# A change to a kernel

A Trainium2 kernel in Tile for eight cores. Each change is traced through the code before it is run; then its result is given, and at the end why.

## The inputs

From the reference program:

~~~python
D_MODEL = 1024
BATCH = 1
SEQ = 512
DEPTH = 1
HEAD_DIM = 64
NSA_HEADS = 8
NSA_KV_GROUPS = 2
NSA_REP = NSA_HEADS // NSA_KV_GROUPS
SB_HEADS = 8
CMP_BLOCK = 32
CMP_STRIDE = 16
CMP_HIDDEN = 2 * HEAD_DIM
SEL_BLOCK = 64
SEL_TOPK = 8
WINDOW = 512
Q_BLOCK = 128
SEL_Q_CHUNK = 64
D_FF = -(-8 * D_MODEL // (3 * 256)) * 256
RMS_EPS = 1e-6
NEG_INF = -1e30
FORCE_PRIORITY = 1e4
ATTN_SCALE = 1.0 / math.sqrt(HEAD_DIM)
NSA_Q_DIM = NSA_HEADS * HEAD_DIM
NSA_KV_DIM = 6 * NSA_KV_GROUPS * HEAD_DIM
NSA_GATE_DIM = 3 * NSA_HEADS
SB_QKV_DIM = 3 * SB_HEADS * HEAD_DIM
MERGE_DIM = 2 * D_MODEL
D_IN = NSA_Q_DIM + NSA_KV_DIM + NSA_GATE_DIM + SB_QKV_DIM + MERGE_DIM
IN_SPLITS = (NSA_Q_DIM, NSA_Q_DIM + NSA_KV_DIM, NSA_Q_DIM + NSA_KV_DIM + NSA_GATE_DIM,
             NSA_Q_DIM + NSA_KV_DIM + NSA_GATE_DIM + SB_QKV_DIM)
kernel_name = "hybrid_nsa_stickbreaking_gated_block"
_drawn_inputs = setup_float32
def setup_float32(seed: int = 0) -> dict:
    key = jax.random.key(0)
    ks = jax.random.split(key, 20)
    def dense(k, shape, fan_in):
        return jax.random.normal(k, shape, jnp.float32) * (fan_in ** -0.5)
    def gain(k, shape):
        return 1.0 + 0.05 * jax.random.normal(k, shape, jnp.float32)
    L = DEPTH
    cmp_in = CMP_BLOCK * HEAD_DIM
    return {
        "x": jax.random.normal(ks[0], (BATCH, SEQ, D_MODEL), jnp.float32),
        "c": jax.random.normal(ks[1], (BATCH, D_MODEL), jnp.float32),
        "w_ada": dense(ks[2], (L, D_MODEL, 6 * D_MODEL), D_MODEL),
        "b_ada": 0.02 * jax.random.normal(ks[3], (L, 6 * D_MODEL), jnp.float32),
        "norm_mix_g": gain(ks[4], (L, D_MODEL)),
        "w_in": dense(ks[5], (L, D_MODEL, D_IN), D_MODEL),
        "cmp_pos_k": 0.02 * jax.random.normal(ks[6], (L, CMP_BLOCK, HEAD_DIM), jnp.float32),
        "cmp_w1_k": dense(ks[7], (L, cmp_in, CMP_HIDDEN), cmp_in),
        "cmp_w2_k": dense(ks[8], (L, CMP_HIDDEN, HEAD_DIM), CMP_HIDDEN),
        "cmp_pos_v": 0.02 * jax.random.normal(ks[9], (L, CMP_BLOCK, HEAD_DIM), jnp.float32),
        "cmp_w1_v": dense(ks[10], (L, cmp_in, CMP_HIDDEN), cmp_in),
        "cmp_w2_v": dense(ks[11], (L, CMP_HIDDEN, HEAD_DIM), CMP_HIDDEN),
        "w_proj_a": dense(ks[12], (L, NSA_Q_DIM, D_MODEL), NSA_Q_DIM),
        "w_proj_b": dense(ks[13], (L, SB_HEADS * HEAD_DIM, D_MODEL), SB_HEADS * HEAD_DIM),
        "w_out": dense(ks[14], (L, D_MODEL, D_MODEL), D_MODEL),
        "norm_ffn_g": gain(ks[15], (L, D_MODEL)),
        "w_ffn_gate": dense(ks[16], (L, D_MODEL, D_FF), D_MODEL),
        "w_ffn_up": dense(ks[17], (L, D_MODEL, D_FF), D_MODEL),
        "w_ffn_down": dense(ks[18], (L, D_FF, D_MODEL), D_FF),
        "norm_final_g": gain(ks[19], (D_MODEL,)),
    }
def setup_float32(seed=0):
    import zlib
    import numpy as np
    out = dict(_drawn_inputs(seed))
    spreads = {}
    factors = {'cmp_pos_k': 174.793, 'cmp_pos_v': 28.519}
    for name, (base, spread) in spreads.items():
        noise = np.random.default_rng([zlib.crc32(name.encode()), seed]).standard_normal(out[name].shape)
        drawn = base * np.exp(spread * noise) if base else spread * noise
        out[name] = __import__('jax').numpy.asarray(drawn.astype(out[name].dtype))
    for name, factor in factors.items():
        out[name] = (out[name] * factor).astype(out[name].dtype)
    return out
def setup_inputs():
    return {k: jnp.asarray(v).astype(jnp.bfloat16) for k, v in setup_float32(0).items()}
~~~

## The kernel

This version passes the check below.

~~~python
import numpy as np
import ml_dtypes
import concourse.bass as bass
from concourse import mybir
BF = mybir.dt.bfloat16
F32 = mybir.dt.float32
ACT = mybir.ActivationFunctionType
ALU = mybir.AluOpType
AX = mybir.AxisListType
ET = mybir.EngineType
AFTER = mybir.DependencyInfo(mybir.DependencyClass.Sync, mybir.DependencyReason.DATA)
GROUPS = [list(range(8))]
NEG = -1e30
CORES = ("core_a", "core_b", "hbm")
def input_shard_spec():
    return {
        "c": (None, CORES),
        "w_ada": (None, CORES, None),
        "w_ffn_gate": (None, None, CORES),
        "w_ffn_up": (None, None, CORES),
        "w_ffn_down": (None, CORES, None),
    }
def _tables():
    p = np.arange(128)[:, None]
    f = np.arange(128)[None, :]
    causal = np.where(f <= p, 0.0, NEG).astype(np.float32)
    strict = np.where(p < f, 0.0, NEG).astype(np.float32)
    ntri = -(p >= f).astype(np.float32)
    t = p[:, :, None] + 128 * np.arange(4)[None, :, None]
    end = 16 * np.arange(31)[None, None, :] + 31
    cmask = np.where(t >= end, 0.0, NEG).reshape(128, 124).astype(np.float32)
    rowok = (t[:, :, 0] >= 31).astype(np.float32)
    const = np.concatenate([causal, strict, ntri, cmask, rowok], 1)
    slope = 2.0 ** -(np.arange(8) + 1.0)
    rows = np.concatenate([np.arange(512) - 256.0, 16 * np.arange(31) + 31 - 256.0, [0.0]])
    alibi = slope[:, None] * rows[None, :]
    par = np.arange(8)[:, None, None] % 2 == np.arange(2)[None, None, :]
    par = np.broadcast_to(par, (8, 128, 2)).astype(np.float32)
    return const.astype(ml_dtypes.bfloat16), alibi.astype(ml_dtypes.bfloat16), par
def kernel(tc, ins, outs):
    nc = tc.nc
    const_np, alibi_np, par_np = _tables()
    const_d = nc.inline_tensor(const_np, name="const_tab")
    alibi_d = nc.inline_tensor(alibi_np, name="alibi_tab")
    par_d = nc.inline_tensor(par_np, name="par_tab")
    with tc.sbuf_pool(name="sb", bufs=1) as sb, tc.sbuf_pool(name="wk", bufs=3) as wk, tc.psum_pool(
        name="ps", bufs=8
    ) as pp, tc.manual_schedule(engines={ET.PE, ET.Activation, ET.SP}):
        _body(tc, ins, outs, const_d, alibi_d, par_d, sb, wk, pp)
def _body(tc, ins, outs, const_d, alibi_d, par_d, sb, wk, pp):
    nc = tc.nc
    V, S, T, G = nc.vector, nc.scalar, nc.tensor, nc.gpsimd
    ld = nc.sync.dma_start
    def ps(shape, dt=F32):
        return pp.tile(shape, dt, name="ps", tag="ps")
    def T_(shape, dt, name, tag=None):
        return sb.tile(shape, dt, name=name, tag=tag or name)
    ccol = T_([128, 1], BF, "ccol")
    ld(out=ccol[:], in_=ins["c"][0].unsqueeze(1))
    wa = T_([128, 6144], BF, "wa")
    ld(out=wa[:, 0:2048], in_=ins["w_ada"][0, :, 0:2048])
    x_sb = T_([128, 4, 1024], BF, "x_sb")
    for i in range(4):
        ld(out=x_sb[:, i, :], in_=ins["x"][0, i * 128:(i + 1) * 128, :])
    rows = T_([72, 128], BF, "rows")
    S.dma_start(out=rows[0:48, :], in_=ins["b_ada"][0].rearrange("(k p) -> k p", p=128))
    S.dma_start(out=rows[48:56, :], in_=ins["norm_mix_g"][0].rearrange("(k p) -> k p", p=128))
    w2 = T_([128, 2, 64], BF, "w2")
    posr = T_([32, 128], BF, "posr")
    const = T_([128, 512], BF, "const")
    R = T_([128, 8, 576], BF, "R")
    causal = const[:, 0:128]
    strict = const[:, 128:256]
    ntri = const[:, 256:384]
    cmask = const[:, 384:508]
    rowok = const[:, 508:512]
    onesb = T_([128, 128], BF, "onesb")
    G.memset(onesb[:], 1.0)
    ident_t = T_([128, 128], BF, "ident")
    G.affine_select(
        ident_t[:], onesb[:], pattern=[[1, 128]], compare_op=ALU.is_equal, fill=0.0, base=0, channel_multiplier=-1
    )
    ident = ident_t[:]
    nones = T_([128, 128], BF, "nones")
    G.memset(nones[:], -1.0)
    zer = T_([128, 64], BF, "zer")
    G.memset(zer[:], 0.0)
    eps = T_([128, 1], F32, "eps")
    V.memset(eps[:], 1e-6)
    half = T_([128, 4], F32, "half")
    V.memset(half[:], -0.5)
    qa = T_([65, 512], BF, "qa")
    V.memset(qa[64:65, :], 1.0)
    V.memset(R[:, 0:2, 512:528], 0.0)
    cth = T_([128, 1], F32, "cth")
    S.activation(cth[:], ccol[:], ACT.Tanh, scale=0.5)
    csi = T_([128, 1], F32, "csi")
    V.scalar_tensor_tensor(csi[:], cth[:], 1.0, ccol[:], op0=ALU.add, op1=ALU.mult)
    csb = T_([128, 1], BF, "csb")
    V.tensor_scalar_mul(csb[:], csi[:], 0.5)
    def mod_partial(t0, n, name):
        mp = ps([128, n])
        for j in range(n):
            T.matmul(mp[:, j:j + 1], lhsT=wa[:, (t0 + j) * 128:(t0 + j + 1) * 128], rhs=csb[:], start=True, stop=True)
        m = T_([128, n], F32, name + "m")
        return m, V.tensor_copy(m[:], mp[:])
    def share(cc, q, M, m):
        inc = cc.remote_dma_broadcast_einops(M[:], m[:], remote_sem=cc.sems[q], repeat="R p f -> S p R f")
        cc.wait_inc(cc.sems[q], inc, acquire=[M[:]])
    def mod_sum(M, t0, n, name):
        o = T_([128, n], F32, name)
        V.tensor_reduce(o[:], M[:].rearrange("p r f -> p f r"), axis=AX.X, op=ALU.add)
        V.tensor_tensor(o[:], o[:], bcol[:, t0:t0 + n], op=ALU.add)
        return o
    warm = ps([128, 512])
    def keep_warm(n, warm=warm):
        for _ in range(n):
            T.matmul(warm[:], lhsT=onesb[:], rhs=wa[:, 0:512], start=True, stop=True)
    M1g = T_([128, 8, 16], F32, "M1g")
    ms = T_([128, 4], F32, "ms")
    rstd = T_([128, 4], F32, "rstd")
    xn = T_([128, 4, 1024], BF, "xn")
    dum = T_([128, 1], F32, "dum")
    hT = T_([128, 8, 512], BF, "hT")
    gs1 = T_([128, 8], F32, "gs1")
    bcol = T_([128, 56], F32, "bcol")
    cps = ps([128, 56], BF)
    ptt = [ps([128, 2, 512], BF) for _ in range(3)] + [ps([128, 512], BF) for _ in range(2)]
    pts = [ptt[k // 2][:, k % 2, :] for k in range(6)] + [ptt[3][:], ptt[4][:]]
    cc0 = tc.collective(replica_groups=GROUPS, shared_outs=[M1g[:]], sems=1)
    with tc.manual_schedule(engines={ET.DVE, ET.Pool}), cc0 as cc:
        m1, m1c = mod_partial(0, 16, "M1")
        inc = cc.remote_dma_broadcast_einops(M1g[:], m1[:], remote_sem=cc.sems[0], repeat="R p f -> S p R f")
        pid = nc.sync.partition_id()
        W_in = ins["w_in"][0].rearrange("(k p) n -> p k n", p=128)
        wT = T_([128, 8, 576], BF, "wT")
        wV = T_([128, 8, 67], BF, "wV")
        def win(dst, off, n):
            return ld(out=dst, in_=W_in[:, :, bass.ds(off, n)])
        SBO = 1304
        kc = T_([65, 32], BF, "kc")
        par = T_([128, 2], F32, "par")
        def ld_pos(j):
            n = "kv"[j]
            ld(out=posr[16 * j:16 * j + 16, :], in_=ins["cmp_pos_" + n][0].rearrange("(k l) d -> k (l d)", l=2))
            return ld(out=w2[:, j], in_=ins["cmp_w2_" + n][0])
        tc.add_manual_dep(win(wT[:, :, 0:128], pid * 128 + 512, 128).ins, m1c.ins.name, AFTER)
        ld_pos(0)
        win(wT[:, :, 128:192], pid * 64, 64)
        ld_pos(1)
        win(wT[:, :, 192:256], pid * 64 + SBO, 64)
        ld(out=par[:], in_=par_d[bass.ds(pid, 1)].rearrange("o p e -> (o p) e"))
        win(wT[:, :, 256:320], pid * 64 + SBO + 512, 64)
        ld(out=R[64:65, 2, 0:512], in_=alibi_d[bass.ds(pid, 1), 0:512])
        ld(out=R[64:65, 4, 0:512], in_=alibi_d[bass.ds(pid, 1), 0:512])
        win(wV[:, :, 0:64], pid * 64 + SBO + 1024, 64)
        win(wV[:, :, 64:67], pid * 3 + 1280, 3)
        ld(out=const[:], in_=const_d[:, :])
        ld(out=kc[64:65, :], in_=alibi_d[bass.ds(pid, 1), 512:544])
        ld(out=rows[56:64, :], in_=ins["norm_ffn_g"][0].rearrange("(k p) -> k p", p=128))
        ld(out=rows[64:72, :], in_=ins["norm_final_g"].rearrange("(k p) -> k p", p=128))
        w1 = T_([128, 2, 16, 128], BF, "w1")
        def ld_w1(j, after=None):
            d = ld(out=w1[:, j], in_=ins["cmp_w1_" + "kv"[j]][0].rearrange("(k p) n -> p k n", p=128))
            if after is not None:
                tc.add_manual_dep(d.ins, after.ins.name, AFTER)
        ld_w1(0)
        win(wT[:, :, 320:576], pid * 256 + 2840, 256)
        T.transpose(cps[:], rows[0:56, :], ident[0:56, 0:56])
        V.tensor_copy(bcol[:], cps[:])
        def stat(i):
            junk = wk.tile([128, 1024], BF, name="junk", bufs=2)
            if i != 3:
                S.activation(junk[:], x_sb[:, i, :], ACT.Square, scale=1.0 / 32, accum_out=ms[:, i:i + 1])
            else:
                V.scalar_tensor_tensor(
                    junk[:], x_sb[:, i, :], 1.0 / 1024, x_sb[:, i, :], op0=ALU.mult, op1=ALU.mult,
                    accum_out=ms[:, i:i + 1],
                )
            G.tensor_scalar_add(ms[:, i:i + 1], ms[:, i:i + 1], 1e-6)
            G.tensor_tensor(rstd[:, i:i + 1], ms[:, i:i + 1], half[:, 0:1], op=ALU.pow)
        def norm(i):
            V.tensor_scalar_mul(xn[:, i, :], x_sb[:, i, :], rstd[:, i:i + 1])
            for k in range(8):
                T.transpose(pts[k][:, i * 128:(i + 1) * 128], xn[:, i, k * 128:(k + 1) * 128], ident)
        keep_warm(6)
        stat(0)
        stat(1)
        norm(0)
        stat(2)
        stat(3)
        keep_warm(2)
        norm(1)
        cc.wait_inc(cc.sems[0], inc, acquire=[M1g[:]])
        M1 = mod_sum(M1g, 0, 16, "M1")
        V.scalar_tensor_tensor(gs1[:], M1[:, 8:16], 1.0, bcol[:, 48:56], op0=ALU.add, op1=ALU.mult)
        norm(2)
        norm(3)
        for k in range(8):
            if k in (2, 3, 7):
                S.activation(hT[:, k, :], pts[k], ACT.Identity, scale=gs1[:, k:k + 1], bias=M1[:, k:k + 1])
            else:
                V.tensor_scalar(hT[:, k, :], pts[k], gs1[:, k:k + 1], M1[:, k:k + 1], op0=ALU.mult, op1=ALU.add)
        S.activation(dum[:], eps[:], ACT.Softplus)
    OT = [T_([128, 8, 4, 32], BF, f"OT{h}") for h in range(2)]
    M2g = T_([128, 8, 32], F32, "M2g")
    gcol = T_([128, 16], F32, "gcol")
    xoT = T_([128, 8, 64], F32, "xoT")
    HA = [T_([128, n, 8, 32], BF, f"HA{n}") for n in (2, 6)]
    HB = T_([128, 8, 8, 32], BF, "HB")
    Rin = R[0:64, :, 0:512]
    shared = [Rin, M2g[:], OT[0][:], OT[1][:], HA[0][:], HA[1][:], HB[:]]
    with tc.collective(replica_groups=GROUPS, shared_outs=shared, sems=8) as cc:
        def send(q, out, in_, **kw):
            inc = cc.remote_dma_broadcast_einops(out, in_, remote_sem=cc.sems[q], **kw)
            cc.wait_inc(cc.sems[q], inc, acquire=[out])
        def projT(c0, n=128, r0=0):
            o = ps([128, 512])
            for k in range(8):
                T.matmul(o[r0:r0 + n, :], lhsT=wT[:, k, c0:c0 + n], rhs=hT[:, k, :], start=(k == 0), stop=(k == 7))
            return o
        kv = T_([64, 8, 512], BF, "kv", tag="x_sb")
        o = projT(0)
        with tc.manual_schedule(engines={ET.DVE}):
            V.tensor_copy(kv[:, 0, :], o[0:64, :])
            S.copy(kv[:, 4, :], o[64:128, :])
            for g in (0, 4):
                for r in range(1, 4):
                    last = V.tensor_copy(kv[:, g + r, :], kv[:, g, :])
        ld_w1(1, last)
        wp = T_([128, 2, 4, 1024], BF, "wp")
        for hh in range(2):
            for a, nm in enumerate(("w_proj_a", "w_proj_b")):
                ld(
                    out=wp[:, a, 2 * hh:2 * hh + 2],
                    in_=ins[nm][0, 256 * hh:256 * hh + 256].rearrange("(m p) n -> p m n", p=128),
                )
        ld(out=wa[:, 2048:6144], in_=ins["w_ada"][0, :, 2048:6144])
        xo = T_([64, 1024], BF, "xo")
        for h in range(2):
            ld(out=xo[32 * h:32 * h + 32, :], in_=ins["x"][0, bass.ds(pid * 32 + 256 * h, 32), :])
        wo = T_([128, 8, 1024], BF, "wo")
        wgu = T_([128, 2, 8, 352], BF, "wgu")
        wd = T_([128, 3, 1024], BF, "wd")
        def after(insts, gate):
            for d in insts:
                tc.add_manual_dep(d.ins, gate.ins.name, AFTER)
        def ld_wo(kk):
            return ld(
                out=wo[:, 2 * kk:2 * kk + 2],
                in_=ins["w_out"][0, 256 * kk:256 * kk + 256].rearrange("(k p) n -> p k n", p=128),
            )
        ld_wo(0)
        ld_wo(1)
        def ld_ffn(hh, wi, gate):
            w = ins[("w_ffn_gate", "w_ffn_up")[wi]][0, 512 * hh:512 * hh + 512]
            after([ld(out=wgu[:, wi, 4 * hh:4 * hh + 4], in_=w.rearrange("(k p) n -> p k n", p=128))], gate)
        def ld_wd(gate):
            after([
                ld(out=wd[:, 0:2], in_=ins["w_ffn_down"][0, 0:256].rearrange("(k p) n -> p k n", p=128)),
                ld(out=wd[0:96, 2], in_=ins["w_ffn_down"][0, 256:352]),
            ], gate)
        send(3, Rin, kv[:], rearrange="R p S t -> S p R t")
        guard = tc.manual_schedule(engines={ET.DVE})
        guard.__enter__()
        sbq = T_([128, 512], BF, "sbq")
        sbk = T_([128, 512], BF, "sbk")
        o = projT(128)
        S.activation(sbq[64:128, :], o[64:128, :], ACT.Copy, scale=0.125)
        V.tensor_scalar_mul(qa[0:64, :], o[0:64, :], 0.125)
        pc = ps([128, 32], BF)
        T.transpose(pc[:], posr[:], ident[0:32, 0:32])
        for j in range(2):
            V.tensor_copy(R[:, j, 528:560:2], pc[:, 16 * j:16 * j + 16])
        G.tensor_copy(R[64:128, 0, 0:511], R[0:64, 0, 1:512])
        V.tensor_copy(R[64:128, 1, 0:511], R[0:64, 1, 1:512])
        o = projT(256, 64, 64)
        S.copy(sbk[64:128, :], o[64:128, :])
        vtok = T_([128, 4, 3, 128], BF, "vtok")
        gat = T_([128, 4, 3], F32, "gat")
        vps = ps([128, 4, 67])
        for i in range(4):
            for k in range(8):
                T.matmul(
                    vps[:, i, :], lhsT=hT[:, k, i * 128:(i + 1) * 128], rhs=wV[:, k, :], start=(k == 0), stop=(k == 7)
                )
        for e in range(2):
            V.tensor_scalar_mul(vtok[:, :, 2, 64 * e:64 * e + 64], vps[:, :, 0:64], par[:, e:e + 1])
        gin = T_([128, 4, 3], F32, "gin")
        V.tensor_copy(gin[:], vps[:, :, 64:67])
        sp = T_([128, 4, 512], BF, "sp")
        aT = T_([128, 4, 512], BF, "aT")
        def sb_logits(z, j, stop):
            q0 = 128 * j
            T.matmul(z[:, q0:], lhsT=sbk[64:128, q0:q0 + 128], rhs=sbq[64:128, q0:], start=True, stop=False)
            T.matmul(z[:, q0:q0 + 128], lhsT=ident, rhs=strict, start=False, stop=stop)
        for j in (3, 2, 1, 0):
            q0 = 128 * j
            z = ps([128, 512])
            sb_logits(z, j, True)
            S.activation(sp[:, j, q0:], z[:, q0:], ACT.Softplus)
        S.activation(gat[:], gin[:], ACT.Tanh, scale=0.5)
        hid = ps([128, 2, 34])
        def hidden(j):
            for l in range(16):
                T.matmul(
                    hid[:, j, :], lhsT=w1[:, j, l, :], rhs=R[:, j, 2 * l:2 * l + 529:16], start=(l == 0), stop=(l == 15)
                )
        hidden(0)
        vT = ps([128, 4, 2, 64], BF)
        for i in range(4):
            for b in range(2):
                T.transpose(vT[:, i, b, :], R[0:64, 3 + 2 * b, i * 128:(i + 1) * 128], ident[0:64, 0:64])
        V.tensor_scalar_mul(vtok[:, :, 0:2, 0:64], vT[:], par[:, 0:1])
        S.activation(vtok[:, :, 0:2, 64:128], vT[:], ACT.Copy, scale=par[:, 1:2])
        po = [ps([128, 2, 256]) for _ in range(2)]
        begun = set()
        def pv(h, a, q0, q1, lhsT, rhs, stop=False):
            T.matmul(
                po[h][:, a, q0 - 256 * h:q1 - 256 * h], lhsT=lhsT, rhs=rhs, start=h not in begun, stop=stop,
                skip_group_check=True,
            )
            begun.add(h)
        def sb_L(j):
            q0 = 128 * j
            L = ps([128, 512])
            sb_logits(L, j, False)
            T.matmul(L[:, q0:], lhsT=ntri, rhs=sp[:, j, q0:], start=False, stop=(j == 3))
            for jj in range(j + 1, 4):
                T.matmul(L[:, 128 * jj:], lhsT=nones[:], rhs=sp[:, jj, 128 * jj:], start=False, stop=(jj == 3))
            S.activation(aT[:, j, q0:], L[:, q0:], ACT.Exp)
        def sb_pv(h):
            for j in range(2 + 2 * h):
                q0 = max(128 * j, 256 * h)
                pv(h, 1, q0, 256 * h + 256, vtok[:, j, 2, :], aT[:, j, q0:256 * h + 256])
        tiles = [(b, i) for i in (3, 2, 1, 0) for b in range(2)]
        nmx = T_([128, 2, 4], F32, "nmx")
        den = T_([128, 2, 4], F32, "den")
        rec = T_([128, 2, 4], F32, "rec")
        pbuf, xbuf = {}, {}
        def att_s(t):
            b, i = tiles[t]
            n = 128 * (i + 1)
            s = ps([128, 512])
            T.matmul(s[:, 0:n], lhsT=qa[:, i * 128:(i + 1) * 128], rhs=R[0:65, 2 + 2 * b, 0:n], start=True, stop=False)
            T.matmul(s[:, n - 128:n], lhsT=ident, rhs=causal, start=False, stop=True)
            V.tensor_reduce(nmx[:, b, i:i + 1], s[:, 0:n], axis=AX.X, op=ALU.max, negate=True)
            p = wk.tile([128, 512], BF, name="p", bufs=5)
            S.activation(p[:, 0:n], s[:, 0:n], ACT.Exp, bias=nmx[:, b, i:i + 1], accum_out=den[:, b, i:i + 1])
            pbuf[t] = p
        def att_n(t):
            b, i = tiles[t]
            n = 128 * (i + 1)
            p = pbuf[t]
            V.reciprocal(rec[:, b, i:i + 1], den[:, b, i:i + 1])
            V.tensor_scalar(
                p[:, 0:n], p[:, 0:n], rec[:, b, i:i + 1], gat[:, i, 1 + b:2 + b], op0=ALU.mult, op1=ALU.mult
            )
        def att_t(t):
            b, i = tiles[t]
            pt = ps([128, 512], BF)
            for j in range(i + 1):
                T.transpose(pt[:, j * 128:(j + 1) * 128], pbuf[t][:, j * 128:(j + 1) * 128], ident)
            x = wk.tile([128, 512], BF, name="pT", bufs=5)
            V.tensor_copy(x[:, 0:128 * (i + 1)], pt[:, 0:128 * (i + 1)])
            xbuf[t] = x
        def att_p(t):
            b, i = tiles[t]
            for j in range(i + 1):
                pv(
                    i // 2, 0, i * 128, (i + 1) * 128, vtok[:, j, b, :], xbuf[t][:, j * 128:(j + 1) * 128]
                )
        oT = [T_([128, 4, 256], BF, f"oT{h}") for h in range(2)]
        mps = {}
        def merge(h, m):
            if m == 0:
                mps[h] = ps([128, 2, 256])
            for k in range(8):
                T.matmul(
                    mps[h][:, m], lhsT=wT[:, k, 320 + 128 * m:448 + 128 * m], rhs=hT[:, k, 256 * h:256 * h + 256],
                    start=(m == 0 and k == 0), stop=(k == 7), skip_group_check=True,
                )
            if m == 1:
                S.activation(oT[h][:, 2:4], mps[h][:], ACT.Tanh, scale=0.5)
        sbuf_ = {}
        def late_s(i):
            n = 128 * (i + 1)
            s = ps([128, 2, n])
            for b in range(2):
                T.matmul(
                    s[:, b], lhsT=qa[:, i * 128:(i + 1) * 128], rhs=R[0:65, 2 + 2 * b, 0:n], start=(b == 0), stop=False,
                    skip_group_check=True,
                )
                T.matmul(s[:, b, n - 128:n], lhsT=ident, rhs=causal, start=False, stop=True, skip_group_check=True)
            sbuf_[i] = s
        def late_r(i):
            n = 128 * (i + 1)
            s = sbuf_[i]
            V.tensor_reduce(nmx[:, :, i], s[:], axis=AX.X, op=ALU.max, negate=True)
            p = wk.tile([128, 2, n], BF, name=f"lp{i}", bufs=1)
            for b in range(2):
                S.activation(p[:, b], s[:, b], ACT.Exp, bias=nmx[:, b, i:i + 1], accum_out=den[:, b, i:i + 1])
            pbuf[8 + i] = p
        def late_n(i):
            V.reciprocal(rec[:, :, i], den[:, :, i])
            for b in range(2):
                p = pbuf[8 + i][:, b]
                V.tensor_scalar(p, p, rec[:, b, i:i + 1], gat[:, i, 1 + b:2 + b], op0=ALU.mult, op1=ALU.mult)
        def late_t(i):
            pt = ps([128, 2, i + 1, 128], BF)
            for b in range(2):
                for j in range(i + 1):
                    T.transpose(pt[:, b, j], pbuf[8 + i][:, b, j * 128:(j + 1) * 128], ident)
            x = wk.tile([128, 2, i + 1, 128], BF, name=f"lx{i}", bufs=1)
            V.tensor_copy(x[:], pt[:])
            xbuf[8 + i] = x
        def late_p(i):
            for b in range(2):
                for j in range(i + 1):
                    pv(0, 0, i * 128, (i + 1) * 128, vtok[:, j, b, :], xbuf[8 + i][:, b, j])
        sb_L(3)
        att_s(0)
        sb_L(2)
        hidden(1)
        hx = T_([128, 2, 31], F32, "hx")
        pb = T_([128, 2], F32, "pb")
        V.tensor_copy(pb[:], hid[:, :, 33])
        for j in range(2):
            V.tensor_scalar_add(hx[:, j, :], hid[:, j, 0:31], pb[:, j:j + 1])
        hu = T_([128, 2, 31], F32, "hu")
        G.tensor_tensor(hu[:], hx[:], hx[:], op=ALU.mult)
        G.tensor_scalar(hu[:], hu[:], 0.044715, 1.0, op0=ALU.mult, op1=ALU.add)
        G.tensor_tensor(hu[:], hu[:], hx[:], op=ALU.mult)
        att_s(1)
        V.tensor_scalar(gat[:], gat[:], 0.5, 0.5, op0=ALU.mult, op1=ALU.add)
        V.tensor_tensor(gat[:, :, 0], gat[:, :, 0], rowok, op=ALU.mult)
        sb_L(1)
        att_n(0)
        sb_L(0)
        att_t(0)
        S.activation(hu[:], hu[:], ACT.Tanh, scale=0.7978845608028654)
        V.scalar_tensor_tensor(hu[:], hu[:], 1.0, hx[:], op0=ALU.add, op1=ALU.mult)
        hg = T_([128, 2, 31], BF, "hg")
        V.tensor_scalar_mul(hg[:], hu[:], 0.5)
        att_s(2)
        att_n(1)
        merge(1, 0)
        att_t(1)
        kcp = ps([128, 31])
        T.matmul(kcp[0:64, :], lhsT=w2[:, 0, :], rhs=hg[:, 0, :], start=True, stop=True)
        V.tensor_copy(kc[0:64, 0:31], kcp[0:64, :])
        vcp = ps([128, 64])
        T.matmul(vcp[0:31, :], lhsT=hg[:, 1, :], rhs=w2[:, 1, :], start=True, stop=True)
        vc = T_([31, 128], BF, "vc")
        for e in range(2):
            V.tensor_scalar_mul(vc[:, 64 * e:64 * e + 64], vcp[0:31, :], par[0:31, e:e + 1])
        att_n(2)
        att_p(0)
        merge(1, 1)
        sc = ps([128, 4, 31])
        T.matmul(
            sc[:].rearrange("p a b -> p (a b)"), lhsT=ident, rhs=cmask, start=True, stop=False, skip_group_check=True
        )
        for i in range(4):
            T.matmul(
                sc[:, i, :], lhsT=qa[:, i * 128:(i + 1) * 128], rhs=kc[:, 0:31], start=False, stop=(i == 3),
                skip_group_check=True,
            )
        cmx = T_([128, 4], F32, "cmx")
        att_t(2)
        V.tensor_reduce(cmx[:], sc[:], axis=AX.X, op=ALU.max)
        cs = T_([128, 4, 31], F32, "cs")
        V.tensor_tensor(cs[:], sc[:], cmx[:].unsqueeze(2).to_broadcast([128, 4, 31]), op=ALU.subtract)
        S.activation(cs[:], cs[:], ACT.Exp)
        att_s(3)
        att_p(1)
        cden = T_([128, 4], F32, "cden")
        V.tensor_reduce(cden[:], cs[:], axis=AX.X, op=ALU.add)
        V.reciprocal(cden[:], cden[:])
        V.tensor_tensor(cden[:], cden[:], gat[:, :, 0], op=ALU.mult)
        cp = T_([128, 4, 31], BF, "cp")
        V.tensor_tensor(cp[:], cs[:], cden[:].unsqueeze(2).to_broadcast([128, 4, 31]), op=ALU.mult)
        att_n(3)
        sb_pv(1)
        merge(0, 0)
        att_p(2)
        cpt = ps([32, 512], BF)
        for i in range(4):
            T.transpose(cpt[0:31, i * 128:(i + 1) * 128], cp[:, i, :], ident)
        att_t(3)
        cpT = T_([31, 512], BF, "cpT")
        V.tensor_copy(cpT[:], cpt[0:31, :])
        V.tensor_copy(oT[1][:, 1], po[1][:, 1])
        late_s(1)
        late_s(0)
        att_p(3)
        OP = [T_([128, 4, 2, 32], BF, f"OP{h}") for h in range(2)]
        def pair_heads(h):
            ot = OT[h][:, :, 0:2, :].rearrange("p (m e) a t -> p m e a t", e=2)
            V.tensor_tensor(OP[h][:], ot[:, :, 0], ot[:, :, 1], op=ALU.add)
        def att_out(h):
            pv(h, 0, 256 * h, 256 * h + 256, vc[:], cpT[:, 256 * h:256 * h + 256], stop=True)
            gate = V.tensor_copy(oT[h][:, 0], po[h][:, 0])
            send(2 if h else 4, OT[h][:], oT[h][:], rearrange="R p a (S t) -> S p R a t")
            return gate
        gate = att_out(1)
        after([ld_wo(2)], gate)
        late_r(1)
        late_r(0)
        merge(0, 1)
        m2, gate = mod_partial(16, 32, "M2")
        after([ld_wo(3)], gate)
        ld_ffn(0, 0, gate)
        send(0, M2g[:], m2[:], repeat="R p f -> S p R f")
        gfull = ps([128, 72], BF)
        T.transpose(gfull[:], rows[:, :], ident[0:72, 0:72])
        V.tensor_copy(gcol[:], gfull[:, 56:72])
        xop = ps([128, 8, 64], BF)
        for k in range(8):
            T.transpose(xop[:, k, :], xo[:, k * 128:(k + 1) * 128], ident[0:64, 0:64])
        S.copy(xoT[:], xop[:])
        late_n(1)
        late_n(0)
        sb_pv(0)
        V.tensor_copy(oT[0][:, 1], po[0][:, 1])
        S.activation(dum[:], eps[:], ACT.Sqrt)
        late_t(1)
        late_t(0)
        late_p(1)
        late_p(0)
        pair_heads(1)
        gate = att_out(0)
        for hh, wi in ((0, 1), (1, 0), (1, 1)):
            ld_ffn(hh, wi, gate)
        yT = [T_([128, 8, 32], BF, f"yT{h}") for h in range(2)]
        x1 = [T_([128, 8, 32], F32, f"x1{h}") for h in range(2)]
        def col(v, n, w=32):
            return v.unsqueeze(2).to_broadcast([128, n, w])
        ybuf = {}
        def y_mm(h, ch):
            y = ps([128, 2, 4, 32])
            for c4 in range(4):
                c = 4 * ch + c4
                for a in range(2):
                    for m in range(4):
                        T.matmul(
                            y[:, a, c4, :], lhsT=wp[:, a, m, c * 128:(c + 1) * 128], rhs=OP[h][:, m, a, :],
                            start=(m == 0), stop=(m == 3),
                        )
            ybuf[h, ch] = y
        def y_ev(h, ch):
            y0 = wk.tile([128, 2, 4, 32], F32, name="y0", bufs=2)
            for a in range(2):
                r = 4 * a + 2 * ch
                V.scalar_tensor_tensor(
                    y0[:, a].rearrange("p (r m) t -> p r m t", m=2), OT[h][:, r:r + 2, 2:4, :], 1.0,
                    ybuf[h, ch][:, a].rearrange("p (r m) t -> p r m t", m=2), op0=ALU.add, op1=ALU.mult,
                )
            V.tensor_tensor(yT[h][:, 4 * ch:4 * ch + 4], y0[:, 0], y0[:, 1], op=ALU.add)
        px = {}
        def w_out(h, kh):
            if kh == 0:
                px[h] = ps([128, 8, 32])
            for k in range(4 * kh, 4 * kh + 4):
                for c in range(8):
                    T.matmul(
                        px[h][:, c, :], lhsT=wo[:, k, c * 128:(c + 1) * 128], rhs=yT[h][:, k, :],
                        start=(k == 0 and c == 0), stop=(k == 7), skip_group_check=True,
                    )
        sq, xs = {}, {}
        def x1_part(h):
            V.tensor_tensor(x1[h][:], px[h][:], col(g1h[:], 8), op=ALU.mult)
            V.tensor_tensor(x1[h][:], x1[h][:], xoT[:, :, 32 * h:32 * h + 32], op=ALU.add)
            sq[h] = wk.tile([128, 8, 32], BF, name="sq", bufs=2)
            S.activation(sq[h][:], x1[h][:], ACT.Square, scale=1.0 / 32)
            xs[h] = wk.tile([128, 8, 32], F32, name="xs", bufs=2)
            G.tensor_tensor(xs[h][:], x1[h][:], col(gs2[:], 8), op=ALU.mult)
        rsb = {}
        def h2_stat(h):
            pm = ps([128, 32])
            for c in range(8):
                T.matmul(pm[:], lhsT=onesb[:], rhs=sq[h][:, c, :], start=(c == 0), stop=(c == 7))
            rsb[h] = wk.tile([128, 32], F32, name="rs", bufs=2)
            S.activation(rsb[h][:], pm[:], ACT.Sqrt, bias=eps[:])
            V.reciprocal(rsb[h][:], rsb[h][:])
        def h2_mul(h):
            out = []
            for q, (k0, n) in enumerate(((0, 2), (2, 6))):
                cs_ = slice(k0, k0 + n)
                h2 = wk.tile([128, n, 32], BF, name=f"h2{q}", bufs=2)
                V.tensor_tensor(
                    xs[h][:, cs_], xs[h][:, cs_], rsb[h][:].unsqueeze(1).to_broadcast([128, n, 32]), op=ALU.mult
                )
                gate = V.tensor_tensor(h2[:], xs[h][:, cs_], col(M2[:, 8 + k0:8 + k0 + n], n), op=ALU.add)
                dst = HA[q][:] if h else HB[:, cs_]
                out.append(cc.remote_dma_broadcast_einops(
                    dst, h2[:], remote_sem=cc.sems[5 + q if h else 7], repeat="R p k t -> S p k R t"
                ))
            if h:
                for q in range(2):
                    cc.wait_inc(cc.sems[5 + q], out[q], acquire=[HA[q][:]])
            else:
                cc.wait_inc(cc.sems[7], out[0] + out[1], acquire=[HB[:]])
            return gate
        y_mm(1, 0)
        y_ev(1, 0)
        y_mm(1, 1)
        y_ev(1, 1)
        M2 = mod_sum(M2g, 16, 32, "M2")
        g1h = T_([128, 8], F32, "g1h")
        V.tensor_scalar_mul(g1h[:], M2[:, 0:8], 0.5)
        gs2 = T_([128, 8], F32, "gs2")
        V.scalar_tensor_tensor(gs2[:], M2[:, 16:24], 1.0, gcol[:, 0:8], op0=ALU.add, op1=ALU.mult)
        w_out(1, 0)
        w_out(1, 1)
        pair_heads(0)
        x1_part(1)
        y_mm(0, 0)
        y_ev(0, 0)
        h2_stat(1)
        gate = h2_mul(1)
        ld_wd(gate)
        y_mm(0, 1)
        y_ev(0, 1)
        w_out(0, 0)
        w_out(0, 1)
        x1_part(0)
        guard.__exit__(None, None, None)
        act = [T_([128, 3, 256], BF, f"act{h}", tag=("w1", "xn")[h]) for h in range(2)]
        def hk(h, k):
            if h:
                return HA[0][:, k] if k < 2 else HA[1][:, k - 2]
            return HB[:, k]
        def gate_up(h, f, o, k):
            for wi in range(2):
                T.matmul(
                    o[:, wi, :], lhsT=wgu[:, wi, k, f * 128:f * 128 + 128], rhs=hk(h, k),
                    start=(k == 0 and wi == 0), stop=(k == 7), skip_group_check=True,
                )
        def act_f(h, f, o):
            sg = wk.tile([128, 256], F32, name="sg", bufs=2)
            S.activation(sg[:], o[:, 0, :], ACT.Silu)
            V.tensor_tensor(act[h][:, f, :], sg[:], o[:, 1, :], op=ALU.mult)
        def up_half(h, hook0, hook1):
            o = ps([128, 2, 256])
            t2 = ps([128, 2, 2, 96])
            for k in range(8):
                gate_up(h, 0, o, k)
                for i in range(2):
                    T.matmul(
                        t2[:, i], lhsT=hk(h, k)[:, 4 * i:4 * i + 4, :], rhs=wgu[:, :, k, 256:352],
                        start=(k == 0 and i == 0), stop=(k == 7), skip_group_check=True,
                    )
                hook0(k)
            a2 = wk.tile([128, 2, 96], BF, name="a2", bufs=2)
            sg = wk.tile([128, 2, 96], F32, name="sg2", bufs=2)
            S.activation(sg[:], t2[:, :, 0, :], ACT.Silu)
            V.tensor_tensor(a2[:], sg[:], t2[:, :, 1, :], op=ALU.mult)
            act_f(h, 0, o)
            o = ps([128, 2, 256])
            for k in range(8):
                gate_up(h, 1, o, k)
                hook1(k)
                if k == 6:
                    a2t = ps([96, 2, 128], BF)
                    for i in range(2):
                        T.transpose(a2t[:, i, :], a2[:, i, :], ident)
                    V.tensor_copy(act[h][0:96, 2, :], a2t[:].rearrange("p a b -> p (a b)"))
            act_f(h, 1, o)
            if h == 0:
                S.activation(dum[:], eps[:], ACT.Sqrt)
        def hook_hb(k):
            if k == 3:
                h2_stat(0)
                h2_mul(0)
                S.activation(dum[:], eps[:], ACT.Silu)
        up_half(1, hook_hb, lambda k: None)
    F = [[T_([128, 8, 2, 32], BF, f"F{h}{q}") for q in range(4)] for h in range(2)]
    O = [T_([32, 8, 1024], BF, f"O{h}", tag=("wp", "wo")[h]) for h in range(2)]
    shared = [t[:] for t in F[0] + F[1] + O]
    with tc.collective(replica_groups=GROUPS, shared_outs=shared, sems=5) as cc:
        def down_half(h):
            oos = {}
            def down(q, fs):
                if q not in oos:
                    oos[q] = ps([128, 2, 256])
                for f in fs:
                    n = 128 if f < 2 else 96
                    for c2 in range(2):
                        c = 2 * q + c2
                        T.matmul(
                            oos[q][:, c2, :], lhsT=wd[0:n, f, c * 128:(c + 1) * 128], rhs=act[h][0:n, f, :],
                            start=(f == 0 and c2 == 0), stop=(f == 1), skip_group_check=True,
                        )
            down(0, (0, 2))
            down(1, (0, 2))
            incs = []
            for q in range(4):
                down(q, (0, 2, 1) if q > 1 else (1,))
                fo = wk.tile([128, 2, 256], BF, name=f"fo{q}", bufs=1)
                if q % 2:
                    last = S.copy(fo[:], oos[q][:])
                else:
                    V.tensor_copy(fo[:], oos[q][:])
                sem = 0 if h else (2 if q == 3 else 1)
                incs.append(cc.remote_dma_broadcast_einops(
                    F[h][q][:], fo[:], remote_sem=cc.sems[sem], rearrange="R p c (S t) -> S p R c t"
                ))
            if h:
                cc.wait_inc(cc.sems[0], sum(incs), acquire=[t[:] for t in F[h]])
            else:
                cc.wait_inc(cc.sems[1], sum(incs[0:3]), acquire=[t[:] for t in F[h][0:3]])
                cc.wait_inc(cc.sems[2], incs[3], acquire=[F[h][3][:]])
            return last
        x2 = [T_([128, 8, 32], F32, f"x2{h}") for h in range(2)]
        sq2 = [T_([128, 8, 32], BF, f"sq2{h}") for h in range(2)]
        xg = [T_([128, 8, 32], BF, f"xg{h}") for h in range(2)]
        fin = {}
        def tail_sum(h, qs):
            if h not in fin:
                fin[h] = ps([128, 4, 2, 32])
            for q in qs:
                for R_ in range(8):
                    T.matmul(
                        fin[h][:, q], lhsT=ident, rhs=F[h][q][:, R_, :, :],
                        start=(q == 0 and R_ == 0), stop=(R_ == 7), skip_group_check=True,
                    )
        def tail_x2(h, c, n):
            cs_ = slice(c, c + n)
            sm = fin[h][:].rearrange("p q c t -> p (q c) t")
            V.tensor_tensor(x2[h][:, cs_], sm[:, cs_], col(M2[:, 24 + c:24 + c + n], n), op=ALU.mult)
            V.tensor_tensor(x2[h][:, cs_], x2[h][:, cs_], x1[h][:, cs_], op=ALU.add)
            S.activation(sq2[h][:, cs_], x2[h][:, cs_], ACT.Square, scale=1.0 / 32)
            V.tensor_tensor(xg[h][:, cs_], x2[h][:, cs_], col(gcol[:, 8 + c:8 + c + n], n), op=ALU.mult)
        stat = {}
        def tail_stat(h, c0, n):
            if c0 == 0:
                stat[h] = (ps([32, 1]), [ps([32, 512], BF) for _ in range(2)])
            pf, pt = stat[h]
            for c in range(c0, c0 + n):
                T.matmul(pf[:], lhsT=sq2[h][:, c, :], rhs=onesb[:, 0:1], start=(c == 0), stop=(c == 7))
            for c in range(c0, c0 + n):
                T.transpose(pt[c // 4][:, (c % 4) * 128:(c % 4 + 1) * 128], xg[h][:, c, :], ident)
        def tail_out(h):
            pf, pt = stat[h]
            frs = wk.tile([32, 1], F32, name="frs", bufs=2)
            fr2 = wk.tile([32, 1], F32, name="fr2", bufs=2)
            if h:
                V.tensor_scalar_add(frs[:], pf[:], 1e-6)
                G.tensor_tensor(fr2[:], frs[:], half[0:32, 0:1], op=ALU.pow)
            else:
                S.activation(frs[:], pf[:], ACT.Sqrt, bias=eps[0:32])
                V.reciprocal(fr2[:], frs[:])
            os_ = T_([32, 1024], BF, f"os{h}")
            V.tensor_scalar_mul(os_[:, 0:512], pt[0][:], fr2[:])
            S.activation(os_[:, 512:1024], pt[1][:], ACT.Copy, scale=fr2[:])
            inc = cc.remote_dma_broadcast_einops(O[h][:], os_[:], remote_sem=cc.sems[3 + h], repeat="R p f -> S p R f")
            cc.wait_inc(cc.sems[3 + h], inc, acquire=[O[h][:]])
        def store(h):
            return ld(out=outs[0][0, 256 * h:256 * h + 256].rearrange("(r t) d -> t r d", t=32), in_=O[h][:])
        down_half(1)
        def hook0(k):
            if k == 5:
                tail_sum(1, range(4))
                tail_x2(1, 0, 8)
        def hook1(k):
            if k == 1:
                tail_stat(1, 0, 8)
                tail_out(1)
        up_half(0, hook0, hook1)
        after([store(1)], down_half(0))
        tail_sum(0, range(3))
        tail_x2(0, 0, 6)
        tail_sum(0, (3,))
        tail_stat(0, 0, 6)
        tail_x2(0, 6, 2)
        tail_stat(0, 6, 2)
        tail_out(0)
        store(0)
~~~

## The check

Each version is built for the chip and then run in the instruction-level simulator with its race detector on. The run must end, and the outputs must be finite and agree with the reference within bounds. A version can fail by a data race, a semaphore race, a deadlock, NaN or inf, wrong values, a read of memory that it has not written, or a refusal by the build. The simulator fills memory that was never written with NaN and refuses most reads of bytes that still belong to an earlier tile. Tile gives a tile its slot at its first write; tiles of one tag take their slots in the order in which the code first writes them, while other ready work may be reordered; a deadlock over slots is found when the kernel is built.

## Change 1, to the kernel above

~~~diff
--- before.py
+++ after.py
@@ -2,6 +2,7 @@
 import ml_dtypes
 import concourse.bass as bass
 from concourse import mybir
+from concourse.replica_groups import get_cc_xor_peer_info
 BF = mybir.dt.bfloat16
 F32 = mybir.dt.float32
 ACT = mybir.ActivationFunctionType
@@ -751,11 +752,28 @@
             else:
                 S.activation(frs[:], pf[:], ACT.Sqrt, bias=eps[0:32])
                 V.reciprocal(fr2[:], frs[:])
-            os_ = T_([32, 1024], BF, f"os{h}")
+            os_ = O[h][:, 0, :] if h == 0 else T_([32, 1024], BF, "os1")[:]
             V.tensor_scalar_mul(os_[:, 0:512], pt[0][:], fr2[:])
             S.activation(os_[:, 512:1024], pt[1][:], ACT.Copy, scale=fr2[:])
-            inc = cc.remote_dma_broadcast_einops(O[h][:], os_[:], remote_sem=cc.sems[3 + h], repeat="R p f -> S p R f")
-            cc.wait_inc(cc.sems[3 + h], inc, acquire=[O[h][:]])
+            if h:
+                inc = cc.remote_dma_broadcast_einops(
+                    O[h][:], os_, remote_sem=cc.sems[3], repeat="R p f -> S p R f"
+                )
+                cc.wait_inc(cc.sems[3], inc, acquire=[O[h][:]])
+            else:
+                for arm in tc.SwitchCoreId([ET.Pool], n=128):
+                    rank = arm.logical % 8
+                    if rank:
+                        to = get_cc_xor_peer_info(arm.logical, rank)
+                        cc.remote_dma(
+                            O[h][:, rank, :], os_, remote_sem=cc.sems[4], pid=to.peer_pid,
+                            routing_id=to.peer_routing_id, dma_engine_mask=to.peer_dma_mask,
+                        )
+                    else:
+                        masks = [get_cc_xor_peer_info(arm.logical + r, r).peer_dma_mask for r in range(1, 8)]
+                        cc.wait_inc(
+                            cc.sems[4], sum(m.bit_count() for m in masks), acquire=[O[h][:, 1:8, :]]
+                        )
         def store(h):
             return ld(out=outs[0][0, 256 * h:256 * h + 256].rearrange("(r t) d -> t r d", t=32), in_=O[h][:])
         down_half(1)
~~~

### Trace

1. The diff, hunk by hunk.
   - The import adds `get_cc_xor_peer_info`.
   - `os_` for h=0 becomes `O[h][:, 0, :]`, a [32,1024] view of `O[0]` (pool `sb`, tag "wp"). For h=1 it stays a private tile "os1", now held as an access pattern.
   - For h=1 the send and wait are the old ones, on sems[3].
   - For h=0 the broadcast is replaced by a 128-arm switch on Pool. Arms with rank 1 to 7 issue one `cc.remote_dma` into `O[0][:, rank, :]` with sems[4]. Arms with rank 0 only wait on sems[4], acquiring `O[0][:, 1:8, :]`.
   - `store(h)` is unchanged.

2. Shapes and space. `O[0]` is [32, 8, 1024] BF, which is 16384 bytes per partition. `wp` is [128, 2, 4, 1024] BF, also 16384 bytes. The shared tag does not grow, and the tile "os0" (2048 bytes) disappears, so space shrinks. `os_[:, 0:512]` and `os_[:, 512:1024]` slice a [32,1024] view in both cases.

3. Operand legality of the two writers. `V.tensor_scalar_mul(os_[:, 0:512], pt[0][:], fr2[:])` reads a PSUM tile on partitions 0-31 and writes SBUF. `S.activation(os_[:, 512:1024], ...)` does the same with the other half. The destination starts 0 or 1024 bytes into the `O[0]` row, in BF. Both are element-aligned SBUF writes from engines that may write SBUF. Closed.

4. Does the new local write of `O[0]` hit live `wp` data? The last readers of `wp` are the `y_mm(0, 1)` matmuls, before `w_out(0, 0)`. The values written to `os_` come from `pt`, which descends through x2, F[0] and act[0] from x1[0], which needs those matmuls. On the same core the reads are therefore finished by data dependence. For remote writes, `shared_outs` still lists `O`, as before. Closed as to `wp` readers.

5. Who sends to whom? With group base 0: arm logical 1 has rank 1 and xor peer 1^1 = 0. Arm 4 has rank 4 and peer 4^4 = 0. Arm 7 has rank 7 and peer 0. So every nonzero rank sends to core 0 alone, since only one `remote_dma` is issued per arm. For the second base, arm 9 has rank 1 and peer 9^1 = 8, the base of its group. This is a gather to rank 0, not an all-gather.

6. What arrives on each core?
   - Core 0: slot 0 is written locally, and slot r for r=1..7 is written by core r. All eight slots are filled.
   - Core 1: slot 0 is written locally with core 1's own rows. No core addresses core 1, so slots 1 to 7 receive nothing.
   - Core 7: the same as core 1.

   The destination expression `O[h][:, rank, :]` in arm r names the address on the peer. It does not write the sender's own slot r.

7. Semaphore count on core 0. The wait asks for the sum over r=1..7 of the bit counts of the masks from `get_cc_xor_peer_info(arm.logical + r, r)`. That is the same call the sender with logical r makes, so the masks match sender by sender. If each participating engine posts one increment, the sum is the full count; the Trainium skill states that each participating engine's last descriptor is a +1 write for a DMA's semaphore. How `cc.remote_dma` counts its remote increment is not in the printed lines, so no fault is claimed from it. The arrivals may come in any order, but only the total is waited for.

8. Do the unwaiting cores race on sems[4]? On cores 1 to 7 sems[4] is neither incremented nor waited for. On core 0 only this one wait uses it. sems[3] is used only by h=1, as before, and sems 0, 1 and 2 are untouched. No second increment stream meets that wait. Closed.

9. Overlap of local and remote writes. On core 0, local writes go to slot 0 (bytes 0-2047 of the row) and remote writes to slots 1-7 (bytes 2048-16383). The byte ranges are disjoint. On core r the outgoing DMA reads slot 0 after the two local writers, through Tile's dependency on `os_`. The final store also reads slot 0, and two reads do not conflict. No data race is visible here.

10. What reads `O[0]`? The last line, `store(0)`, is outside the switch, so all eight cores run it. Its source is `in_=O[h][:]`, all eight slots: [32, 8, 1024]. Trips by hand:
    - Core 0, slots 0, 1, 4 and 7: written by core 0, core 1, core 4 and core 7, under the wait. Defined.
    - Core 1, slot 0: written locally. Slot 1: no writer on this core. Slot 4: none. Slot 7: none.
    - Core 7: likewise only slot 0.

    Is there some earlier write of slots 1-7 under the name `O[0]` on cores 1 to 7? `O` is mentioned only in its creation, the `shared` list, `tail_out` and `store`. No memset or broadcast for h=0 remains. The old `repeat="R p f -> S p R f"` broadcast was the line that filled those slots on every core, and it is gone.

11. What do those bytes hold? The tag is "wp", so the slot last belonged to `wp`, filled by the four `w_proj_a`/`w_proj_b` loads. Partitions 0-31, bytes 2048-16383, therefore still carry projection weights, which belong to an earlier tile. The stated rule of the simulator is to refuse most reads of bytes that still belong to an earlier tile. On cores 1 to 7 `store(0)` reads 7 × 2048 = 14336 such bytes per partition.

12. Could `acquire=[O[h][:, 1:8, :]]` count as the writer for all cores? It sits in the rank-0 arms only, and it stands for data that lands on that core. At run time cores 1 to 7 take another arm with no wait and no arrival. At trace time the arms may satisfy Tile's bookkeeping, which would let the build through, but not the run on those cores.

13. Were the read to be tolerated, what would be stored? Core 1 would write its own slot-0 rows to output rows 0-31 of the first half, where core 0's rows belong, and weights to rows 32-255. These are finite values that do not match. Only a check confined to core 0 and blind to stale bytes would accept this; the printed lines do not say which cores' outputs are compared.

14. Is core 0's order sound for its own store? The Pool wait acquires slots 1-7, and the store reads the acquired range and slot 0. Tile orders SP after the switch through those accesses. Core 0's copy is complete.

15. Weighing. No deadlock, semaphore race or data race follows from the printed lines. The certain event on every schedule is that cores 1 to 7 run `store(0)` over slots 1-7 of `O[0]` that nothing wrote under that tile, in bytes last owned by `wp`. The refused read comes as the store executes, ahead of any comparison, so it ranks above wrong values. The residual doubts are the unseen bookkeeping of `remote_dma` and whether the other cores' stores are examined. The forecast is a stale or unwritten read, with wrong values as the runner-up.

Verdict before the run: it reads memory that it has not written, or goes out of bounds (chance of passing: 17 in 100).

### Result

The version read memory that it had not written, or went out of bounds.

~~~text
concourse.bass_interp.WorkerFailure: Worker process crashed during simulation: 3 (exit code 1), 5 (exit code 1), 6 (exit code 1), 7 (exit code 1), 8 (exit code 1)
Worker 3 raised RuntimeError: Attempt to read data for sbuf tensor O0_1196 (id: 129) accessed memory that's potentially conflicting with
- wp_317 (line 58, id: 52)
(The other workers' errors are in this exception's `raised`, and on stderr.)
~~~

## Why change 1 failed

Another version passed the same check. Against the failing version:

~~~diff
--- before.py
+++ after.py
@@ -742,6 +742,8 @@
                 T.matmul(pf[:], lhsT=sq2[h][:, c, :], rhs=onesb[:, 0:1], start=(c == 0), stop=(c == 7))
             for c in range(c0, c0 + n):
                 T.transpose(pt[c // 4][:, (c % 4) * 128:(c % 4 + 1) * 128], xg[h][:, c, :], ident)
+        def store(h):
+            return ld(out=outs[0][0, 256 * h:256 * h + 256].rearrange("(r t) d -> t r d", t=32), in_=O[h][:])
         def tail_out(h):
             pf, pt = stat[h]
             frs = wk.tile([32, 1], F32, name="frs", bufs=2)
@@ -761,7 +763,7 @@
                 )
                 cc.wait_inc(cc.sems[3], inc, acquire=[O[h][:]])
             else:
-                for arm in tc.SwitchCoreId([ET.Pool], n=128):
+                for arm in tc.SwitchCoreId([ET.Pool, ET.SP], n=128):
                     rank = arm.logical % 8
                     if rank:
                         to = get_cc_xor_peer_info(arm.logical, rank)
@@ -774,8 +776,7 @@
                         cc.wait_inc(
                             cc.sems[4], sum(m.bit_count() for m in masks), acquire=[O[h][:, 1:8, :]]
                         )
-        def store(h):
-            return ld(out=outs[0][0, 256 * h:256 * h + 256].rearrange("(r t) d -> t r d", t=32), in_=O[h][:])
+                        store(h)
         down_half(1)
         def hook0(k):
             if k == 5:
@@ -794,4 +795,3 @@
         tail_x2(0, 6, 2)
         tail_stat(0, 6, 2)
         tail_out(0)
-        store(0)
~~~

`remote_dma` in each arm with nonzero `rank` sends to peer `arm.logical ^ rank`, which is the group's rank 0: 1^1, 4^4 and 7^7 are all 0. So only rank 0 gets slots 1 to 7 of `O[0]`; every other core holds its own slot 0 and nothing else. `store(0)` after the switch still runs on all cores with `in_=O[h][:]`.

`O0` shares tag "wp", so its other 7 × 2048 = 14336 bytes per partition on those cores still belong to `wp`. The message names exactly that pair: a read of `O0_1196` against `wp_317`. The wait does not stop it: `wait_inc` executes nothing, and the join pads the other arms' count up to rank 0's, so their store goes ahead.

The rule, from the check's text and the message, is that most reads of bytes of an earlier tile are refused, this store's among them. The repair moves `store(h)` into the rank-0 arm, adds `ET.SP` to the switch and drops the trailing `store(0)`. That cures the read; ranks 1 to 7 simply store no first half.

On a chip those cores would copy projection weights into output rows 32 to 255. Whether anyone uses those cores' outputs is not printed, so harm is unclear (not run).

The trace in hindsight. The forecast was right. Step 10 decided it, with step 11 naming `wp`; 14336 recounts correctly.

Step 8 is false: "On cores 1 to 7 sems[4] is neither incremented nor waited for." The join pads their count up to the largest arm's, and their `store(0)` waits for it.

Steps 1 and 8 are also false about sems[3]: step 1 calls h=1's send and wait "the old ones, on sems[3]", and step 8 says sems[3] is used only by h=1 "as before". The kernel's `cc.sems[3 + h]` put h=1 on sems[4] and h=0 on sems[3]; the change swaps the two, without harm here.

Step 14 is false: "The Pool wait acquires slots 1-7". This `wait_inc` runs no wait on Pool without block_collective; core 0's store itself waits for the count.

Steps 7 and 12 rested on unseen builder behaviour; the build did let the program through. The doubt in step 13 is settled: the passing version stores the first half on rank 0 alone, so the check does not need it from the others.

To carry over. When an all-to-all push becomes a gather to one rank, list every later reader of the destination on the ranks that no longer receive, and check whether the tile's tag leaves an earlier tile's bytes there. A wait declared in one arm fills nothing on cores that take another.
